# A change to a kernel

A Trainium2 kernel in Tile. Each change is traced through the code before it is run; then its result is given, and at the end why.

## The inputs

From the reference program:

~~~python
D_MODEL = 1024
BATCH = 1
SEQ = 512
DEPTH = 2
GRID_W = 64
CTX_LEN = 256
EPS = 1e-6
NA_HEADS = 8
NA_HEAD_DIM = 64
NA_WIDTH = NA_HEADS * NA_HEAD_DIM
NA_WIN_R = 8
NA_WIN_C = 16
NA_QBLOCK_C = 16
NA_KBAND_C = NA_QBLOCK_C + NA_WIN_C
POOL_WINDOWS = (2, 4, 8, 16)
POOL_GROUP = 128
POOL_WIDTH = POOL_GROUP * len(POOL_WINDOWS)
MLA_HEADS = 8
MLA_NOPE = 64
MLA_ROPE = 32
MLA_V = 64
MLA_Q_RANK = 512
MLA_KV_RANK = 256
MLA_QBLOCK = 128
ROPE_BASE = 10000.0
N_BRANCH = 3
BRANCH_W = 512
D_FF = 2816
CONV_W = 3
IN_SIZES = (NA_WIDTH, NA_WIDTH, NA_WIDTH, POOL_WIDTH, MLA_Q_RANK, MLA_KV_RANK, MLA_ROPE, N_BRANCH * D_MODEL)
IN_COLS = 3 * NA_WIDTH + POOL_WIDTH + MLA_Q_RANK + MLA_KV_RANK + MLA_ROPE + N_BRANCH * D_MODEL
kernel_name = 'hybrid_dit_na_pool_mla_block'
_drawn_inputs = setup_inputs
def setup_inputs(seed: int = 0) -> dict:
    key = jax.random.key(seed)
    ks = jax.random.split(key, 24)
    f32 = jnp.float32
    def nrm(k, shape, s):
        return jax.random.normal(k, shape, f32) * s
    def gain(k, n):
        return 1.0 + 0.05 * jax.random.normal(k, (DEPTH, n), f32)
    return {
        'x': nrm(ks[0], (BATCH, SEQ, D_MODEL), 1.0),
        'c': nrm(ks[1], (BATCH, D_MODEL), 1.0),
        'ctx': nrm(ks[2], (BATCH, CTX_LEN, D_MODEL), 1.0),
        'c_ctx': nrm(ks[3], (D_MODEL,), 1.0),
        'w_ada': nrm(ks[4], (DEPTH, D_MODEL, 6 * D_MODEL), 0.5 * D_MODEL ** -0.5),
        'b_ada': nrm(ks[5], (DEPTH, 6 * D_MODEL), 0.02),
        'norm_pre1': gain(ks[6], D_MODEL),
        'norm_post1': gain(ks[7], D_MODEL),
        'norm_pre2': gain(ks[8], D_MODEL),
        'norm_post2': gain(ks[9], D_MODEL),
        'w_in': nrm(ks[10], (DEPTH, D_MODEL, IN_COLS), D_MODEL ** -0.5),
        'na_rpb': nrm(ks[11], (DEPTH, NA_HEADS, 2 * NA_WIN_R - 1, 2 * NA_WIN_C - 1), 0.1),
        'pool_w': nrm(ks[12], (DEPTH, len(POOL_WINDOWS), POOL_GROUP, POOL_GROUP), POOL_GROUP ** -0.5),
        'pool_scale': 1.0 + 0.1 * jax.random.normal(ks[13], (DEPTH, POOL_WIDTH), f32),
        'mla_q_norm': gain(ks[14], MLA_Q_RANK),
        'w_uq': nrm(ks[15], (DEPTH, MLA_Q_RANK, MLA_HEADS * (MLA_NOPE + MLA_ROPE)), MLA_Q_RANK ** -0.5),
        'mla_kv_norm': gain(ks[16], MLA_KV_RANK),
        'w_ukv': nrm(ks[17], (DEPTH, MLA_KV_RANK, MLA_HEADS * (MLA_NOPE + MLA_V)), MLA_KV_RANK ** -0.5),
        'w_branch': nrm(ks[18], (DEPTH, N_BRANCH, BRANCH_W, D_MODEL), BRANCH_W ** -0.5),
        'w_o': nrm(ks[19], (DEPTH, D_MODEL, D_MODEL), D_MODEL ** -0.5),
        'w_up': nrm(ks[20], (DEPTH, D_MODEL, 2 * D_FF), D_MODEL ** -0.5),
        'conv_w': nrm(ks[21], (DEPTH, CONV_W, 2 * D_FF), CONV_W ** -0.5),
        'conv_b': nrm(ks[22], (DEPTH, 2 * D_FF), 0.02),
        'w_down': nrm(ks[23], (DEPTH, D_FF, D_MODEL), D_FF ** -0.5),
    }
def setup_inputs(seed=0):
    import zlib
    import numpy as np
    out = dict(_drawn_inputs(seed))
    spreads = {}
    factors = {'norm_post1': 2.743,
     'norm_post2': 2.789,
     'na_rpb': 8.0,
     'mla_q_norm': 8.0,
     'mla_kv_norm': 8.0,
     'conv_b': 5.55}
    for name, (base, spread) in spreads.items():
        noise = np.random.default_rng([zlib.crc32(name.encode()), seed]).standard_normal(out[name].shape)
        drawn = base * np.exp(spread * noise) if base else spread * noise
        out[name] = jnp.asarray(drawn.astype(out[name].dtype))
    for name, factor in factors.items():
        out[name] = (out[name] * factor).astype(out[name].dtype)
    return out
~~~

## The kernel

This version passes the check below. Parts that the changes do not touch are left out, as marked.

~~~python
import math
from contextlib import ExitStack
import concourse.bass as bass
import concourse.tile as tile
from concourse import mybir
from concourse.masks import make_identity
F32 = mybir.dt.float32
F32R = mybir.dt.float32r
AF = mybir.ActivationFunctionType
ALU = mybir.AluOpType
AX = mybir.AxisListType
PSUM = bass.MemoryType.PSUM
DRAM = bass.MemoryType.DRAM
D = 1024
KD = 8
SX = 512
SC = 256
NL = 2
EPS = 1e-6
FF = 2816
NFT = FF // 128
NEG = -1.0e30
HP = 100
BC = 704
PACE0, PACE1 = 12000.0, 6000.0
POOL_NORM = ()
# ... lines 27 to 33 stand in the diff
NWIN = 47
BIAS_OF_BLOCK = (0, 1, 1, 2)
BAND0 = (0, 8, 24, 32)
class Need:
    def __init__(self, reads=(), takes=(), at=0.0):
        self.reads, self.takes, self.at = reads, takes, at
class Sched:
    HOP = 230.0
    SLACK = 1500.0
    def __init__(self):
        self.t = 0.0
        self.ready, self.last, self.slots, self.slot_of = {}, {}, {}, {}
        self.busy = {}
        self.npool, self.by = 0, {}
        self.back, self.end = None, 0.0
    def pool(self, pool, bufs):
        return _Pool(self, pool, bufs)
    def took(self, key, bufs, name):
        sl = self.slots.setdefault(key, [])
        war = 0.0
        if len(sl) >= bufs:
            old = min(sl, key=lambda x: self.last.get(x, 0.0))
            sl.remove(old)
            war = self.last.get(old, 0.0)
        sl.append(name)
        self.ready[name] = self.last[name] = war
    def free_at(self, key, bufs):
        sl = self.slots.get(key, [])
        return 0.0 if len(sl) < bufs else min(self.last.get(x, 0.0) for x in sl) + self.HOP
    def put(self, eng, start, dur):
        q = self.busy.setdefault(eng, [])
        while len(q) > 40:
            q.pop(0)
        lo = q[0][0] if q else 0.0
        start = max(start, lo)
        for n, (a, b) in enumerate(q):
            if start + dur <= a:
                q.insert(n, (start, start + dur))
                return start + dur
            start = max(start, b)
        q.append((start, start + dur))
        return start + dur
    def op(self, eng, dur, outs, ins, late=0.0):
        t = 0.0
        for x in ins + outs:
            if x in self.ready:
                t = max(t, self.ready[x] + (120.0 if self.by.get(x) == eng else 200.0))
        e = self.end = self.put(eng, t, dur)
        for x in ins + outs:
            if x in self.ready:
                self.last[x] = max(self.last[x], e)
        for x in outs:
            if x in self.ready:
                self.ready[x], self.by[x] = e + late, eng
    def pe(self, dur, out, ins):
        for x in ins:
            if x in self.ready:
                self.t = max(self.t, self.ready[x] + self.HOP)
        if out in self.ready:
            self.t = max(self.t, self.ready[out])
        self.t += dur
        for x in ins + [out]:
            if x in self.ready:
                self.last[x] = max(self.last[x], self.t)
        if out in self.ready:
            self.ready[out], self.by[out] = self.t, "T"
    def when(self, w):
        t = w.at
        for x in w.reads:
            t = max(t, self.ready.get(x.name, 0.0) + self.HOP + self.SLACK)
        for p, tag, bufs in w.takes:
            t = max(t, p.free_at(tag, bufs))
        return t
    def step(self, u):
        w = next(u[3])
        u[2] = w if callable(w) or isinstance(w, Need) else self.t + w
    def run(self, gens):
        live = [[p, n, 0.0, g] for n, (p, g) in enumerate(gens)]
        while live:
            best = None
            for u in live + ([self.back] if self.back else []):
                w = u[2]
                if callable(w):
                    if not w():
                        continue
# ... lines 119 to 142 left out
class _Pool:
    def __init__(self, sch, pool, bufs):
        self.sch, self.pool, self.bufs = sch, pool, bufs
        sch.npool += 1
        self.id = sch.npool
    def tile(self, shape, dt, tag=None, bufs=None, name=None):
        kw = {} if bufs is None else {"bufs": bufs}
        t = self.pool.tile(shape, dt, tag=tag or name, name=name, **kw)
        self.sch.took((self.id, tag or name), bufs or self.bufs, t.name)
        return t
    def free_at(self, tag, bufs):
        return self.sch.free_at((self.id, tag), bufs or self.bufs)
class _Eng:
# ... lines 156 to 158 left out
    def __getattr__(self, op):
        f = getattr(self.eng, op)
        def call(*a, **kw):
            r = f(*a, **kw)
            outs, ins, n, psum, ptr = [], [], 0, False, 0
            for k, v in list(enumerate(a)) + list(kw.items()):
                if hasattr(v, "shape") and hasattr(v, "name"):
                    (outs if k in ("out", "accum_out", 0) else ins).append(v.name)
                    m = 1
                    for d in v.shape[1:]:
# ... lines 169 to 172 left out
            if self.key == "D":
                self.sch.op("D", 4.0 * n * kw["out"].shape[0] / DRATE, outs, ins, 2000.0)
# ... lines 175 to 185 left out
class _NC:
    def __init__(self, sch, nc):
        self.vector = _Eng(sch, "V", nc.vector)
        self.scalar = _Eng(sch, "A", nc.scalar)
        self.gpsimd = _Eng(sch, "P", nc.gpsimd)
        self.sync = _Eng(sch, "D", nc.sync)
        self.tensor = nc.tensor
def body(tc, I, out):
    sch = Sched()
    nc = _NC(sch, tc.nc)
    es = ExitStack()
    def mm(out, lhsT, rhs, start, stop):
        n = 1
        for d in rhs.shape[1:]:
            n *= d
        sch.pe(max(n, 256) * 0.4167 + 2.5 if rhs.dtype == F32R else max(n, 16) * 1.667, out.name, [lhsT.name, rhs.name])
        nc.tensor.matmul(out=out, lhsT=lhsT, rhs=rhs, start=start, stop=stop)
    def tr(out, in_):
        sch.pe(109, out.name, [in_.name])
        nc.tensor.transpose(out=out, in_=in_, identity=ident)
    const = es.enter_context(tc.tile_pool(name="const", bufs=1))
    dram = es.enter_context(tc.tile_pool(name="dram", bufs=1, space=DRAM))
    wp = sch.pool(es.enter_context(tc.tile_pool(name="wp", bufs=1)), 1)
    sm = es.enter_context(tc.tile_pool(name="sm", bufs=8))
    ad = es.enter_context(tc.tile_pool(name="ad", bufs=1))
    psum = {}
    pes = [ExitStack()]
    def psum_pools(name, nmm, n1):
        pes[0].close()
        pes[0] = ExitStack()
        psum["mm"] = sch.pool(pes[0].enter_context(tc.tile_pool(name="mm" + name, bufs=nmm, space=PSUM, reuse_waits="tile")), nmm)
        if n1:
            psum["p1"] = sch.pool(pes[0].enter_context(tc.tile_pool(name="p1" + name, bufs=n1, space=PSUM, reuse_waits="tile")), n1)
    class _P:
        def __init__(self, k):
            self.k = k
        def tile(self, *a, **kw):
            return psum[self.k].tile(*a, **kw)
        def free_at(self, tag, bufs):
            return psum[self.k].free_at(tag, bufs)
    pmm, ps1 = _P("mm"), _P("p1")
    MM, P1 = (pmm, "mm", None), (ps1, "p1", None)
    psum_pools("h", 3, 2)
    man = ExitStack()
    man.enter_context(tc.manual_schedule(engines={mybir.EngineType.PE}))
    ident = const.tile([128, 128], F32, name="ident")
    make_identity(tc.nc, ident)
    ones = const.tile([128, 128], F32, name="ones")
    nc.vector.memset(ones, 1.0)
    sel = const.tile([128, 4], F32, name="sel")
    nc.vector.memset(sel, 0.0)
    nc.vector.memset(sel[:, 0:1], 1.0)
    nc.vector.memset(sel[:, 3:4], 1.0)
    mhalf = const.tile([128, 8], F32, name="mhalf")
    nc.vector.memset(mhalf, -0.5)
    rope_c = const.tile([128, 768], F32, name="rope_c")
    xs = [dram.tile([SX, D], F32, name=f"xs{i}") for i in range(3)]
    cs = [dram.tile([SC, D], F32, name=f"cs{i}") for i in range(2)]
    moda = [dram.tile([2, 6 * D], F32, name=f"moda{i}") for i in range(NL)]
    accd = [dram.tile([8, 128, 768], F32, name=f"accd{i}") for i in range(NL)]
    gated = [dram.tile([8, 128, 768], F32, name=f"gated{i}") for i in range(NL)]
    cnt = {"lo": 0}
    def split(src, n, hi, lo, eng=None, scale=None):
        if scale is not None:
            nc.scalar.activation(out=hi, in_=src, func=AF.Copy, scale=scale)
            nc.vector.scalar_tensor_tensor(out=lo, in0=src, scalar=scale, in1=hi.bitcast(F32),
                                           op0=ALU.mult, op1=ALU.subtract)
            return
        nc.scalar.copy(out=hi, in_=src)
        cnt["lo"] += 1
        e = eng or (nc.gpsimd if cnt["lo"] % 3 == 0 else nc.vector)
        e.tensor_sub(out=lo, in0=src, in1=hi.bitcast(F32))
    class W:
        def __init__(self, src, shape, scale=None):
            self.src, self.shape, self.scale = src, shape, scale
            self.raw = self.w = None
            self.n = 1
            for s_ in shape:
                self.n *= s_
        def dma(self):
# ... lines 266 to 277 stand in the diff
                else:
                    r = lambda t: t[:, :n].rearrange("p (a k c) -> p a k c", a=self.shape[0], k=self.shape[1])
                self.w, self.whi, self.wlo = (r(hi), r(lo)), hi, lo
            return self.w
    def dense(tasks):
        ws = []
        for w, _ in tasks:
            if w is not None and w not in ws:
                ws.append(w)
        pos = {id(w): n for n, w in enumerate(ws)}
        def ahead(n):
            for m in range(n, min(n + 2, len(ws))):
                ws[m].dma()
            if n < len(ws):
                ws[n].prep()
        ahead(0)
        seen = set()
        for w, g in tasks:
            if w is not None:
                w.prep()
                if id(w) not in seen:
                    seen.add(id(w))
                    ahead(pos[id(w)] + 1)
                yield Need([w.whi, w.wlo], [MM])
            yield from g(w.w if w is not None else None)
    def parts(T):
        return [(0, SX), (SX, T)] if T > SX else [(0, T)]
    def mm3(ps, w, mov, nk, T):
        (wh, wl), (mh, ml) = w, mov
        n = 0
        for k in range(nk):
            for ww, mv in ((wh, ml), (wh, mh), (wl, mh)):
                for a, b in parts(T):
                    mm(out=ps[:, a:b], lhsT=ww[:, k, :], rhs=mv[:, k, a:b], start=n == 0, stop=n == 3 * nk - 1)
                n += 1
            if k < nk - 1:
                yield 0
    def evac(ps, hi, lo, scale=None):
        if scale is None:
            nc.scalar.copy(out=hi, in_=ps)
            nc.vector.tensor_sub(out=lo, in0=ps, in1=hi.bitcast(F32))
        else:
            nc.scalar.activation(out=hi, in_=ps, func=AF.Copy if isinstance(scale, float) else AF.Identity, scale=scale)
            nc.vector.scalar_tensor_tensor(out=lo, in0=ps, scalar=scale, in1=hi.bitcast(F32),
                                           op0=ALU.mult, op1=ALU.subtract)
    def rstd_of(ss, ss2=None):
        r = sm.tile([128, 1], F32, tag="rstd", name="rstd")
        nc.gpsimd.tensor_scalar(out=r, in0=ss, scalar1=1.0 if ss2 is None else ss2, scalar2=D * EPS,
                                op0=ALU.mult if ss2 is None else ALU.add, op1=ALU.add)
        nc.gpsimd.tensor_tensor(out=r, in0=r, in1=mhalf[:, 0:1], op=ALU.pow)
        return r
    st = const.tile([128, 8, 2], F32, name="st")
    tch = sm.tile([128, 16], F32, tag="tch", bufs=2, name="tch")
    cin = sm.tile([128, 16], F32, tag="cin", bufs=1, name="cin")
    nc.sync.dma_start(out=cin, in_=I["c2"])
    nc.scalar.activation(out=tch, in_=cin, func=AF.Tanh, scale=0.5)
    nc.vector.scalar_tensor_tensor(out=tch, in0=tch, scalar=1.0, in1=cin, op0=ALU.add, op1=ALU.mult)
    nc.vector.tensor_scalar_mul(out=st.rearrange("p k s -> p (k s)"), in0=tch, scalar1=0.5)
    def ada_end(l, ch, ps, ns):
        sec, half = ch // 2, ch % 2
        gain = {1: "norm_pre1", 2: "norm_post1", 4: "norm_pre2", 5: "norm_post2"}.get(sec)
        cols = slice(ch * 512, (ch + 1) * 512)
        bt = ad.tile([2, 512], F32, tag="adab", bufs=1, name="adab")
        nc.sync.dma_start(out=bt, in_=I["b_ada2"][l, :, cols])
        rt = ad.tile([2, 512], F32, tag="adar", bufs=1, name="adar")
        nc.vector.tensor_add(out=rt, in0=ps[0:2, :], in1=bt)
        if gain is not None:
            gt = ad.tile([2, 512], F32, tag="adag", bufs=1, name="adag")
            nc.sync.dma_start(out=gt, in_=I[gain][l, :, half * 512:(half + 1) * 512])
            nc.gpsimd.tensor_scalar(out=gt, in0=gt, scalar1=32.0, scalar2=None, op0=ALU.mult)
            add = 1.0 if sec in (1, 4) else 0.0
            nc.vector.scalar_tensor_tensor(out=rt, in0=rt, scalar=add, in1=gt, op0=ALU.add, op1=ALU.mult)
        nc.sync.dma_start(out=moda[l][0:ns, cols], in_=rt[0:ns])
    def ada_raw(l, ch, q):
        raw = wp.tile([128, 1024], F32, tag="raw", bufs=3, name="rawa")
        nc.sync.dma_start(out=raw, in_=I["w_ada"][l, ch, q])
        return raw
    def ada_back(items, pace):
        for l, ch, ns in items:
            accs = [ad.tile([128, 512], F32, tag="adacc", bufs=2, name="adacc") for _ in range(ns)]
            for q in range(4):
                raw = ada_raw(l, ch, q)
                yield Need([raw])
                for k in (2 * q, 2 * q + 1):
                    w = raw[:, (k % 2) * 512:(k % 2 + 1) * 512]
                    for s in range(ns):
                        sc = st[:, k, s:s + 1]
# ... lines 365 to 372 left out
            for s in range(ns):
                mm(out=ps[0:2, :], lhsT=sel[:, 2 * s:2 * s + 2], rhs=accs[s], start=s == 0, stop=s == ns - 1)
# ... lines 375 to 391 left out
            ps = ps1.tile([128, 512], F32, tag="p1", name="hps")
            for k in range(4):
                tr(ps[:, k * 128:(k + 1) * 128], t[:, (4 * g + k) * 128:(4 * g + k + 1) * 128])
            pv = ps.rearrange("p (k c) -> p k c", k=4)
            evac(pv, hhi[:, 4 * g:4 * g + 4, tt * 128:(tt + 1) * 128], hlo[:, 4 * g:4 * g + 4, tt * 128:(tt + 1) * 128])
    def softmax_tail(P, n, s):
        r = sm.tile([128, 1], F32, tag="rs", name="rs")
        nc.vector.reciprocal(out=r, in_=s)
        nc.vector.tensor_scalar_mul(out=P[:, :n], in0=P[:, :n], scalar1=r)
    def transpose_n(P, n):
        ps = ps1.tile([128, 512], F32, tag="p1", name="tps")
        for i in range(n):
            tr(ps[:, i * 128:(i + 1) * 128], P[:, i * 128:(i + 1) * 128])
        return ps
    def first2(w0, w1, mov, T, dst):
        ws = (w0.prep(), w1.prep())
        for _ in ws:
            dst.append(pmm.tile([128, 1024], F32, tag="mm", name="f2ps"))
        bounds = [(a, a + 256) for a in range(0, T, 256)]
        n = [0, 0]
        for a, b in bounds:
            tts = range(a // 128, b // 128)
            yield lambda: all(t in tokens for t in tts)
            yield Need(at=max(tokens[t] for t in tts) + sch.HOP)
            for q in range(2):
                (wh, wl), (mh, ml) = ws[q], mov
                c = 0
                for k in range(8):
                    for ww, mv in ((wh, ml), (wh, mh), (wl, mh)):
                        mm(out=dst[q][:, a:b], lhsT=ww[:, k, :], rhs=mv[:, k, a:b], start=c == 0, stop=c == 23)
                        c += 1
                yield 0
    tokens = {}
    def token_chain(g, tt):
        yield from g
        tokens[tt] = sch.end
    SIDES = ("left", "right")
    hes = ExitStack()
    hp = hes.enter_context(tc.tile_pool(name="hp0", bufs=1, side="left", reuse_waits="tile"))
    hhi = hp.tile([128, KD, 768], F32R, tag="hhi", name="hhi")
    hlo = hp.tile([128, KD, 768], F32R, tag="hlo", name="hlo")
    f2 = []
    with tc.tile_pool(name="pre0", bufs=1, side="right", reuse_waits="tile") as pre:
        pre = sch.pool(pre, 1)
        sel34 = pre.tile([34, 2], F32, name="sel34")
        nc.vector.memset(sel34, 0.0)
        nc.vector.tensor_copy(out=sel34[0:2], in_=ident[0:2, 0:2])
        nc.vector.tensor_copy(out=sel34[32:34], in_=ident[32:34, 32:34])
        st34 = pre.tile([128, 8, 34], F32R, name="st34")
        nc.gpsimd.memset(st34.bitcast(F32), 0.0)
        nc.vector.tensor_copy(out=st34[:, :, 0:2], in_=st)
        nc.vector.tensor_sub(out=st34[:, :, 32:34], in0=st, in1=st34[:, :, 0:2].bitcast(F32))
        adac = pre.tile([128, 3, 8], F32, name="adac")
        nc.sync.dma_start(out=adac, in_=I["ada_c"])
        nc.vector.tensor_scalar(out=adac[:, 0], in0=adac[:, 0], scalar1=32.0, scalar2=None, op0=ALU.mult)
        nc.vector.tensor_scalar(out=adac[:, 1], in0=adac[:, 1], scalar1=1.0, scalar2=None, op0=ALU.add)
        NRAW = 5
        xnt = pre.tile([128, KD, 768], F32, tag="xnt", name="xnt")
        raws, xin = {}, {}
        def raw_load(n):
            if n < 16:
                raws[n] = pre.tile([128, 1024], F32, tag="raw0", bufs=NRAW, name="raw0")
                nc.sync.dma_start(out=raws[n], in_=I["w_ada0"][n // 2, n % 2])
        def x_load(i):
            xin[i] = pre.tile([128, D], F32, tag="xt", bufs=6, name="xt")
            src, r = (I["x"], i) if i < 4 else (I["ctx"], i - 4)
            nc.sync.dma_start(out=xin[i], in_=src[r * 128:(r + 1) * 128, :])
        w0 = [W(I["w_in"][0, W_U + 3 - n], (8, 128)) for n in range(2)]
        for f, n in START:
            (raw_load, x_load, lambda n: w0[n].dma())[f](n)
        ahl, evs, col = {}, {}, {}
        def x_prep(i):
            xt = xin[i]
            ss = sm.tile([128, 1], F32, tag="ss", name="ss")
            sq = pre.tile([128, D], F32, tag="sq", name="sq")
            nc.scalar.activation(out=sq, in_=xt, func=AF.Square, accum_out=ss)
            r = rstd_of(ss)
            nc.vector.tensor_scalar_mul(out=xt, in0=xt, scalar1=r)
        def x_turn(i):
# ... lines 471 to 481 stand in the diff
                ahl[n] = hi, lo
        def ada_mm(n):
            if n >= 16:
                return
            b, q = n // 2, n % 2
            if q == 0:
                evs[b] = [ps1.tile([128, 512], F32, tag="p1", name="adaps")]
# ... lines 489 to 508 stand in the diff
            for s in range(2):
                c = slice(0, SX) if s == 0 else slice(SX, 768)
                A, B = ab[:, s:s + 1], ab[:, 2 + s:3 + s]
                nc.scalar.activation(out=hhi[:, b, c], in_=xnt[:, b, c], func=AF.Identity, scale=A, bias=B)
                nc.vector.tensor_scalar(out=xnt[:, b, c], in0=xnt[:, b, c], scalar1=A, scalar2=B, op0=ALU.mult, op1=ALU.add)
                nc.vector.tensor_sub(out=hlo[:, b, c], in0=xnt[:, b, c], in1=hhi[:, b, c].bitcast(F32))
        def u_mm(b):
            if b == 0:
                f2.extend(pmm.tile([128, 1024], F32, tag="mm", name="f2ps") for _ in range(2))
            for c in (slice(0, SX), slice(SX, 768)):
                for q in range(2):
                    wh, wl = w0[q].prep()
                    for n, (ww, mv) in enumerate(((wh, hhi), (wl, hhi), (wh, hlo))):
                        mm(out=f2[q][:, c], lhsT=ww[:, b, :], rhs=mv[:, b, c], start=b + n == 0, stop=b + n == 9)
        ada_split(0)
# ... lines 524 to 556 stand in the diff
        last = l == NL - 1
        TA = 768
        TQ = SX if last else 768
        NTT = TQ // 128
        h = (hhi, hlo)
        sA, sB = SIDES if l == 0 else SIDES[::-1]
        def pool_(st_, name, side, bufs=1):
            return sch.pool(st_.enter_context(tc.tile_pool(name=f"{name}{l}", bufs=bufs, side=side, reuse_waits="tile")), bufs)
        def win(i, scale=None):
            return W(I["w_in"][l, i], (8, 128), scale)
        if l == 0:
            nc.sync.dma_start(out=rope_c, in_=I["rope_c"])
        gn = sm.tile([128, 10], F32, tag="gn", bufs=2, name="gn")
        nc.sync.dma_start(out=gn, in_=I["gains"][l])
        qn, kvn, pscale = gn[:, 0:4], gn[:, 4:6], gn[:, 6:10]
        nc.vector.tensor_scalar_mul(out=qn, in0=qn, scalar1=ATT_SCALE)
        def gate(w, tgt):
            ps = pmm.tile([128, 1024], F32, tag="mm", name="gps")
            yield from mm3(ps, w, h, 8, TQ)
            nc.scalar.activation(out=tgt, in_=ps[:, :TQ], func=AF.Tanh, scale=0.5)
        def branch(w, o, tg):
            ps = pmm.tile([128, 1024], F32, tag="mm", name="mps")
            yield from mm3(ps, w, o, 4, TQ)
            return nc.vector.scalar_tensor_tensor(out=tg, in0=tg, scalar=1.0, in1=ps[:, :TQ], op0=ALU.add, op1=ALU.mult)
        OFF = ((16, 0, SX), (16 + SX + 16, SX, SC))
        NP = 16 + SX + 16 + (SC + 16 if not last else 0)
        strs = OFF[:1] if last else OFF
        pbe = ExitStack()
        pb = pool_(pbe, "pb", sB)
        ophi = pb.tile([128, 4, TQ], F32R, tag="ophi", name="ophi")
        oplo = pb.tile([128, 4, TQ], F32R, tag="oplo", name="oplo")
        pool_d = {}
        def pool_u(g, ps=None):
            def run(w):
                p = ps
                if p is None:
                    p = pmm.tile([128, 1024], F32, tag="mm", name="ups")
                    yield from mm3(p, w, h, 8, TQ)
                eng = nc.vector if g > 1 else nc.gpsimd
                u = pb.tile([128, 816], F32, tag="u", bufs=2, name="u")
                eng.memset(u[:, :NP], 0.0)
                for o, t0, n in strs:
                    nc.scalar.copy(out=u[:, o:o + n], in_=p[:, t0:t0 + n])
                s = u
                for step in range(g + 1):
                    s2 = pb.tile([128, 816], F32, tag="s", bufs=2, name="s")
                    eng.memset(s2[:, 0:8], 0.0)
                    eng.memset(s2[:, NP - 8:NP], 0.0)
                    if step == 0:
                        eng.tensor_add(out=s2[:, 8:NP - 8], in0=s[:, 7:NP - 9], in1=s[:, 8:NP - 8])
                    else:
                        q = 1 << (step - 1)
                        eng.tensor_add(out=s2[:, 8:NP - 8], in0=s[:, 8 - q:NP - 8 - q], in1=s[:, 8 + q:NP - 8 + q])
                    s = s2
                ic = pb.tile([128, 768], F32, tag="ic", bufs=2, name="ic")
                nc.sync.dma_start(out=ic, in_=I["icnt"][g:g + 1, :].to_broadcast([128, 768]))
                dd = pb.tile([128, 768], F32, tag="dd", bufs=2, name="dd")
                for o, t0, n in strs:
                    nc.vector.tensor_mul(out=dd[:, t0:t0 + n], in0=s[:, o:o + n], in1=ic[:, t0:t0 + n])
                    nc.vector.tensor_sub(out=dd[:, t0:t0 + n], in0=dd[:, t0:t0 + n], in1=u[:, o:o + n])
                dh = pb.tile([128, 1, TQ], F32R, tag="dh", bufs=4, name="dh")
                dl = pb.tile([128, 1, TQ], F32R, tag="dl", bufs=4, name="dl")
                split(dd[:, :TQ], TQ, dh[:, 0], dl[:, 0], nc.vector)
                pwr = pb.tile([128, 128], F32, tag="pwr", bufs=4, name="pwr")
                nc.sync.dma_start(out=pwr, in_=I["pool_w"][l, g])
                pwh = pb.tile([128, 1, 128], F32R, tag="pwh", bufs=4, name="pwh")
                pwl = pb.tile([128, 1, 128], F32R, tag="pwl", bufs=4, name="pwl")
                split(pwr, 128, pwh[:, 0], pwl[:, 0], nc.vector)
                pool_d[g] = (pwh, pwl), (dh, dl)
            return run
        def pool_mix(g):
            def run(_):
                ps = pmm.tile([128, 1024], F32, tag="mm", name="pwps")
                yield from mm3(ps, *pool_d[g], 1, TQ)
                evac(ps[:, :TQ], ophi[:, g], oplo[:, g], pscale[:, g:g + 1])
            return run
        def blk(t):
            return t.rearrange("p (b r c) -> p b r c", b=8, r=8)
        def rowm(t):
            return t.rearrange("p (r b c) -> p b r c", b=8, r=8)
        def evac_na(ps, hi, lo, T):
            evac(rowm(ps[:, :SX]), blk(hi[:, :SX]), blk(lo[:, :SX]))
            if T > SX:
                evac(ps[:, SX:T], hi[:, SX:T], lo[:, SX:T])
        qkvt = {}
        def na_proj(p, which):
            def run(w):
                T = TQ if which == "q" else TA
                ps = pmm.tile([128, 1024], F32, tag="mm", name=which + "ps")
                yield from mm3(ps, w, h, 8, T)
                if which != "v":
                    hi = na.tile([128, 768], F32R, tag="qkv", bufs=10, name=which + "h")
                    lo = na.tile([128, 768], F32R, tag="qkv", bufs=10, name=which + "l")
                    evac_na(ps, hi, lo, T)
                    qkvt[p, which] = (hi, lo)
                    return
                v = na.tile([128, 768], F32, tag="qkv", bufs=10, name="v")
                nc.scalar.copy(out=blk(v[:, :SX]), in_=rowm(ps[:, :SX]))
                nc.scalar.copy(out=v[:, SX:], in_=ps[:, SX:TA])
                qkvt[p, "v"] = v
            return run
        def na_vt(p):
            def run(_):
# ... lines 660 to 663 left out
                for i0 in range(0, 10, 4):
# ... lines 665 to 668 left out
                    nc.scalar.copy(out=vt[:, i0:i0 + n, :], in_=tp[:, :n * 128].rearrange("p (k c) -> p k c", k=n))
# ... lines 670 to 674 left out
        def na_unit(p, e, j):
# ... lines 676 to 678 left out
            rows = slice(64 * e, 64 * e + 64)
# ... lines 680 to 687 left out
            for c0 in (0, 256):
                k0 = 8 * BAND0[j] if c0 == 0 else SX
                for n, (a, b) in enumerate(((0, 1), (0, 0), (1, 0))):
                    mm(out=S[:, c0:c0 + 256], lhsT=(qh, ql)[a][rows, 128 * j:128 * j + 128],
                       rhs=(kh, kl)[b][rows, k0:k0 + 256], start=n == 0, stop=n == 2)
# ... lines 693 to 708 left out
            nc.scalar.copy(out=PT, in_=tp)
            yield Need([PT])
            for i in range(4):
                iv = 2 * j + i if i < 2 else 6 + i
                mm(out=ops[rows, j * 128:(j + 1) * 128], lhsT=vt[:, iv, rows], rhs=PT[:, i * 128:(i + 1) * 128],
# ... lines 714 to 718 left out
        def na_ctx_unit(p, e):
# ... lines 720 to 722 left out
            rows = slice(64 * e, 64 * e + 64)
            S = ps1.tile([128, 512], F32, tag="p1", name="Sc")
            for qt in range(2):
                for n, (a, b) in enumerate(((0, 1), (0, 0), (1, 0))):
                    mm(out=S[:, qt * 256:(qt + 1) * 256], lhsT=(qh, ql)[a][rows, SX + qt * 128:SX + (qt + 1) * 128],
                       rhs=(kh, kl)[b][rows, SX:768], start=n == 0, stop=n == 2)
# ... lines 729 to 742 left out
            nc.scalar.copy(out=PT, in_=tp)
            yield Need([PT], [P1])
            opc = ps1.tile([128, 512], F32, tag="p1", name="opc")
            for qt in range(2):
                for i in range(2):
                    mm(out=opc[rows, qt * 128:(qt + 1) * 128], lhsT=vt[:, 8 + i, rows],
                       rhs=PT[:, (2 * qt + i) * 128:(2 * qt + i + 1) * 128], start=i == 0, stop=i == 1)
            evac(opc[rows, 0:256], nahi[rows, p, SX:768], nalo[rows, p, SX:768])
# ... lines 751 to 814 left out
        for p in range(4):
            us = [(e, j) for e in range(2) for j in range(4)] + ([] if last else [("c", 0), ("c", 1)])
            for e, j in us:
                units.append((p, (lambda p=p, j=j: na_ctx_unit(p, j)) if e == "c" else (lambda p=p, e=e, j=j: na_unit(p, e, j))))
        def stream():
            while units:
                p = units[0][0]
                if p not in ready:
                    yield lambda p=p: p in ready
                    continue
# ... lines 825 to 844 left out
        def kr_task(w):
            ps = pmm.tile([128, 1024], F32, tag="mm", name="krps")
# ... lines 847 to 853 left out
        def c_task(key, i, T):
            def run(w):
                ps = pmm.tile([128, 1024], F32, tag="mm", name="cps")
# ... lines 857 to 868 left out
        def c_norm1(key, nt, T):
            def run(_):
# ... lines 871 to 873 left out
                for i in range(nb):
                    mm(out=ps[:, i:i + 1], lhsT=tot[:, i * 128:(i + 1) * 128], rhs=ones[:, 0:1], start=True, stop=True)
# ... lines 876 to 880 left out
                for i in range(nb):
                    rb = cr.tile([128, 128], F32, tag="rb", bufs=6, name="rb")
                    nc.gpsimd.tensor_scalar(out=rb, in0=ones, scalar1=rc[:, i:i + 1], scalar2=None, op0=ALU.mult)
                    cst[key, "rb"].append(rb)
                yield 0
            return run
        def c_norm2(key, nt, T, gg, dh, dl):
            def run(_):
                nb = T // 128
                yield Need(cst[key, "rb"], [MM])
                rs = pmm.tile([128, 1024], F32, tag="mm", name="rsps")
                for i in range(nb):
                    mm(out=rs[:, i * 128:(i + 1) * 128], lhsT=cst[key, "rb"][i], rhs=ident, start=True, stop=True)
# ... lines 894 to 927 left out
        for e, ro in ((0, 64), (1, 32)):
            kk = krt[ro:ro + 32]
            nc.scalar.copy(out=Kt[e][0][ro:ro + 32], in_=kk)
            nc.vector.tensor_sub(out=Kt[e][1][ro:ro + 32], in0=kk, in1=Kt[e][0][ro:ro + 32].bitcast(F32))
        ml = pool_(mes, "ml", sB, 2)
        V = ml.tile([128, 6, 8, 128], F32R, tag="V", bufs=1, name="V")
        def v_task(w):
            wvh, wvl = w
            for tt in range(6):
                ps = ps1.tile([128, 512], F32, tag="p1", name="vps")
                n = 0
                for k in range(2):
                    for a, b in ((ckh, wvl), (ckh, wvh), (ckl, wvh)):
                        mm(out=ps, lhsT=a[:, k, tt * 128:(tt + 1) * 128], rhs=b[:, k, :], start=n == 0, stop=n == 5)
# ... lines 942 to 947 left out
        def piece(wk, mov, nk, a, b, res):
            yield Need((), [P1])
            ps = ps1.tile([128, 512], F32, tag="p1", name="pps")
            res.append(ps[:, :b - a])
            n = 0
            for k in range(nk):
                for ww, mv in ((0, 1), (0, 0), (1, 0)):
                    mm(out=res[-1], lhsT=wk[ww][:, k, :], rhs=mov[mv][:, k, a:b], start=n == 0, stop=n == 3 * nk - 1)
# ... lines 956 to 959 left out
        def rope_task(g):
            def run(w):
                rh = ml.tile([128, TQ], F32R, tag="rh", bufs=1, name="rh")
                rl = ml.tile([128, TQ], F32R, tag="rl", bufs=1, name="rl")
                for a, b in parts(TQ):
                    ts = []
                    for q, tab in enumerate((rope_c, rope_s)):
# ... lines 967 to 970 left out
                        ts.append(t[:, :b - a])
                    nc.gpsimd.tensor_add(out=ts[0], in0=ts[0], in1=ts[1])
                    nc.scalar.copy(out=rh[:, a:b], in_=ts[0])
# ... lines 974 to 976 left out
        def pair_task(p):
            def run(w):
                for key, mov, nk, k0, T in (("k", (ckh, ckl), 2, 4, TA), ("q", (cqh, cql), 4, 0, TQ)):
                    hi = ml.tile([128, T], F32R, tag=key + "h", bufs=1, name=key + "h")
                    lo = ml.tile([128, T], F32R, tag=key + "l", bufs=1, name=key + "l")
                    for a, b in parts(T):
                        r = []
                        yield from piece((w[0][:, k0:], w[1][:, k0:]), mov, nk, a, b, r)
                        evac(r[0], hi[:, a:b], lo[:, a:b])
                    staged[key] = (hi, lo)
# ... lines 987 to 1006 left out
        def scores(hd, qp, q2):
            e = hd % 2
            kr0, kr1 = KR[e]
            S = pmm.tile([128, 1024], F32, tag="mm", name="S")
            mx = sm.tile([128, 6], F32, tag="mx", name="mxm")
            P = ml.tile([128, 768], F32, tag="P", bufs=NP_, name="P")
            if q2 is not None:
                qs = slice(qp * 256 + q2 * 128, qp * 256 + (q2 + 1) * 128)
                for n, (a, b) in enumerate(((0, 1), (0, 0), (1, 0))):
                    for c0, c1 in ((0, SX), (SX, 768)):
                        mm(out=S[:, c0:c1], lhsT=Qt[e][a][kr0:kr1, qs], rhs=Kt[e][b][kr0:kr1, c0:c1], start=n == 0, stop=n == 2)
# ... lines 1018 to 1020 left out
            else:
                for z in range(2):
                    for n, (a, b) in enumerate(((0, 1), (0, 0), (1, 0))):
                        mm(out=S[:, z * 256:(z + 1) * 256], lhsT=Qt[e][a][kr0:kr1, SX + z * 128:SX + (z + 1) * 128],
# ... lines 1025 to 1044 left out
        def apply(hd, qp):
# ... lines 1046 to 1071 left out
            for i in range(nkt):
                for t in (pth, ptl):
                    mm(out=po[:, 0:256], lhsT=V[:, k0 + i, hd, :], rhs=t[:, i, :], start=n == 0, stop=n == 2 * nkt - 1)
                    n += 1
            o1 = ml.tile([128, 256], F32, tag="o1", bufs=1, name="o1")
            nc.scalar.copy(out=o1[0:64], in_=po[64:128, 0:256])
# ... lines 1078 to 1104 left out
        mhi = mt.tile([128, KD, 768], F32R, tag="mhi", name="mhi")
        mlo = mt.tile([128, KD, 768], F32R, tag="mlo", name="mlo")
# ... lines 1107 to 1109 left out
        for p in range(4):
            nc.scalar.copy(out=omhi[:, p], in_=om[:, p])
# ... lines 1112 to 1127 left out
        with tc.tile_pool(name=f"mg{l}", bufs=2, side=sB, reuse_waits="tile") as mg_:
            mg_ = sch.pool(mg_, 2)
            def mla_merge(d):
                def m(w):
# ... lines 1132 to 1139 left out
                    late.append((d, ac))
# ... lines 1141 to 1155 left out
        with tc.tile_pool(name=f"wo{l}", bufs=1, side=sA, reuse_waits="tile") as wo:
# ... lines 1157 to 1171 left out
            def wo_task():
                G = [load_mod(l, 2, s, wo, f"m2{s}") for s in range(NTT // 4 + (NTT % 4 > 0))]
                for hf in range(2):
# ... lines 1175 to 1179 left out
                    for tt in range(NTT):
                        ps = pmm.tile([128, 1024], F32, tag="mm", name="yps")
                        n = 0
                        for k in range(8):
                            for a, b in ((mhi, ws[k][1]), (mhi, ws[k][0]), (mlo, ws[k][0])):
                                mm(out=ps[:, 0:512], lhsT=a[:, k, tt * 128:(tt + 1) * 128], rhs=b,
# ... lines 1186 to 1211 left out
        def up_task(n):
            def run(w):
                if n < 2:
                    ps = f2[n]
                else:
                    ps = pmm.tile([128, 1024], F32, tag="mm", name="ffps")
# ... lines 1218 to 1237 left out
                for hf in range(2):
# ... lines 1239 to 1243 left out
                    wd.append((wh, wl))
                gts[it] = (gh, gl, wd)
            return run
        def down(tt, its, first):
            ps = pmm.tile([128, 1024], F32, tag="mm", name="dps")
            for hf in range(2):
                n = 0
                for it in its:
                    gh, gl, wd = gts[it]
                    for a, b in ((gh, wd[hf][1]), (gh, wd[hf][0]), (gl, wd[hf][0])):
                        mm(out=ps[:, hf * 512:(hf + 1) * 512], lhsT=a[:, tt * 128:(tt + 1) * 128], rhs=b,
# ... lines 1255 to 1257 left out
            if first:
                nc.scalar.copy(out=y[:, tt], in_=ps)
# ... lines 1260 to 1269 left out
        for gi, gs in enumerate(groups):
            its = list(range(it, it + gs))
            tasks += up[2 * it:2 * it + 2]
            if pend is not None:
                tasks.append((None, down_task(pend, pend[0] == 0)))
# ... lines 1275 to 1283 left out
        with tc.tile_pool(name=f"po{l}", bufs=1, side=sA, reuse_waits="tile") as po_:
# ... lines 1285 to 1288 left out
            def end_down():
                parts3 = {}
                def half(tt, hf, its):
                    if (tt, hf) not in parts3:
                        parts3[tt, hf] = pmm.tile([128, 1024], F32, tag="mm", name="dps")
                    ps = parts3[tt, hf]
                    for it in its:
                        gh, gl, wd = gts[it]
                        for n, (a, b) in enumerate(((gh, wd[hf][1]), (gh, wd[hf][0]), (gl, wd[hf][0]))):
                            mm(out=ps[:, 0:512], lhsT=a[:, tt * 128:(tt + 1) * 128], rhs=b,
# ... lines 1299 to 1347 left out
def _arrays(i):
# ... lines 1349 to 1370 left out
    rows = np.broadcast_to(r8, (8, 8))
    qr = np.concatenate([rows.ravel()] * 2)[:, None]
    kr_ = np.concatenate([rows.ravel()] * 4)[None, :]
# ... lines 1374 to 1377 left out
    for j in (0, 1, 3):
# ... lines 1379 to 1384 left out
        rp.append(padded[:, :, rr, rc].reshape(2, 8, 128, 256))
# ... lines 1386 to 1404 left out
    ab = lambda t: np.stack([t[..., :FF].reshape(t.shape[:-1] + (NFT, 128)), t[..., FF:].reshape(t.shape[:-1] + (NFT, 128))], -2)
    wu = ab(f["w_up"]).reshape(2, 8, 128, 44, 128)
    a["w_up"] = c(wu.transpose(0, 3, 2, 1, 4).reshape(2, 44, 128, 1024))
    cw = np.concatenate([f["conv_w"], f["conv_b"][:, None, :]], 1)
    a["conv"] = c(ab(cw).reshape(2, 4, 44, 128).transpose(0, 3, 2, 1))
# ... lines 1410 to 1421 left out
    for win in (2, 4, 8, 16):
        r = []
        for L in (SX, SC):
            tt = np.arange(L)
            r.append(1.0 / (np.clip(tt + win // 2, 0, L) - np.clip(tt - win // 2, 0, L)))
        ic.append(np.concatenate(r))
    a["icnt"] = c(np.stack(ic).astype(np.float32))
    return a
def kernel(**inputs):
# ... lines 1431 to 1435 left out
    for name, a in _arrays(inputs).items():
        arrays[f"in_{name}"] = a
        I[name] = nc.dram_tensor(f"in_{name}", a.shape, mybir.dt.from_np(a.dtype), kind="ExternalInput").ap()
# ... lines 1439 to 1443 left out
~~~

## The check

Each version is built for the chip and then run in the instruction-level simulator with its race detector on. The run must end, and the outputs must be finite and agree with the reference within bounds. A version can fail by a data race, a semaphore race, a deadlock, NaN or inf, wrong values, a read of memory that it has not written, or a refusal by the build. The simulator fills memory that was never written with NaN and refuses most reads of bytes that still belong to an earlier tile. Tile gives a tile its slot at its first write; tiles of one tag take their slots in the order in which the code first writes them, while other ready work may be reordered; a deadlock over slots is found when the kernel is built.

## Change 1, to the kernel above

~~~diff
--- before.py
+++ after.py
@@ -27,7 +27,8 @@
 KGAP = 800.0
 T_PRI, S_PRI, K_PRI = 2, 0, 1
 DRATE = 360.0
-APOOL = (1, 5, 9, 13)
+APOOL = (7, 9, 11, 13)
+NF, XDVE = 3, (1, 3, 5)
 START = [(0, 0), (1, 0), (0, 1), (1, 1), (1, 2), (1, 3), (1, 4), (1, 5), (0, 2), (2, 0), (0, 3), (2, 1), (0, 4)]
 ATT_SCALE = 96 ** -0.5
 W_Q, W_K, W_V, W_U, W_CQ, W_CKV, W_KR, W_G = 0, 4, 8, 12, 16, 20, 22, 23
@@ -266,12 +267,12 @@
             if self.raw is None:
                 self.raw = wp.tile([128, 1024], F32, tag="raw", bufs=3, name="raw")
                 nc.sync.dma_start(out=self.raw[:, :self.n], in_=self.src)
-        def prep(self):
+        def prep(self, pool=wp):
             if self.w is None:
                 self.dma()
                 n = self.n
-                hi = wp.tile([128, 1024], F32R, tag="whl", bufs=4, name="whi")
-                lo = wp.tile([128, 1024], F32R, tag="whl", bufs=4, name="wlo")
+                hi = pool.tile([128, 1024], F32R, tag="whl", bufs=4, name="whi")
+                lo = pool.tile([128, 1024], F32R, tag="whl", bufs=4, name="wlo")
                 split(self.raw[:, :n], n, hi[:, :n], lo[:, :n], scale=self.scale)
                 if len(self.shape) == 2:
                     r = lambda t: t[:, :n].rearrange("p (k c) -> p k c", k=self.shape[0])
@@ -471,11 +472,12 @@
             ps = pmm.tile([128, 1024], F32, tag="mm", name="xps")
             for k in range(KD):
                 tr(ps[:, k * 128:(k + 1) * 128], xin[i][:, k * 128:(k + 1) * 128])
-            nc.scalar.copy(out=xnt[:, :, i * 128:(i + 1) * 128], in_=ps.rearrange("p (k c) -> p k c", k=KD))
+            (nc.vector.tensor_copy if i in XDVE else nc.scalar.copy)(out=xnt[:, :, i * 128:(i + 1) * 128],
+                                                                     in_=ps.rearrange("p (k c) -> p k c", k=KD))
         def ada_split(n):
-            if n < 16:
-                hi = pre.tile([128, 1024], F32R, tag="ahl", bufs=8, name="ahi")
-                lo = pre.tile([128, 1024], F32R, tag="ahl", bufs=8, name="alo")
+            if 2 * NF <= n < 16:
+                hi = pre.tile([128, 1024], F32R, tag="ahl", bufs=6, name="ahi")
+                lo = pre.tile([128, 1024], F32R, tag="ahl", bufs=6, name="alo")
                 nc.scalar.copy(out=hi, in_=raws[n])
                 (nc.gpsimd if n in APOOL else nc.vector).tensor_sub(out=lo, in0=raws[n], in1=hi.bitcast(F32))
                 raw_load(n + NRAW)
@@ -489,20 +491,26 @@
             ps = evs[b][0]
             for kk in range(4):
                 k = 4 * q + kk
+                if b < NF:
+                    mm(out=ps[0:2, 0:256], lhsT=st[:, k, :], rhs=raws[n][:, kk * 256:(kk + 1) * 256], start=k == 0, stop=k == 7)
+                    continue
                 for x, w in enumerate(ahl[n]):
                     mm(out=ps[0:34, 0:256], lhsT=st34[:, k, :], rhs=w[:, kk * 256:(kk + 1) * 256],
                        start=k + x == 0, stop=k + x == 8)
+            if b < NF:
+                raw_load(n + NRAW)
             if q:
+                rows = 2 if b < NF else 34
                 ev = pre.tile([34, 256], F32, tag="ev", bufs=2, name="ev")
-                nc.vector.tensor_copy(out=ev, in_=ps[0:34, 0:256])
-                evs[b].append(ev)
+                nc.vector.tensor_copy(out=ev[0:rows], in_=ps[0:rows, 0:256])
+                evs[b].append(ev[0:rows])
         def column(b):
             if b >= KD:
                 return
             ps, ev = evs[b]
             for z in range(2):
-                mm(out=ps[:, 256 + 2 * z:258 + 2 * z], lhsT=ev[:, z * 128:(z + 1) * 128], rhs=sel34, start=True, stop=True)
-            ab = pre.tile([128, 4], F32, tag="ab", bufs=3, name="ab")
+                mm(out=ps[:, 256 + 2 * z:258 + 2 * z], lhsT=ev[:, z * 128:(z + 1) * 128], rhs=sel34[0:ev.shape[0]], start=True, stop=True)
+            ab = pre.tile([128, 4], F32, tag="ab", bufs=4, name="ab")
             nc.vector.tensor_scalar(out=ab[:, 0:2], in0=ps[:, 256:258], scalar1=adac[:, 1, b:b + 1],
                                     scalar2=adac[:, 0, b:b + 1], op0=ALU.add, op1=ALU.mult)
             nc.vector.tensor_scalar(out=ab[:, 2:4], in0=ps[:, 258:260], scalar1=adac[:, 2, b:b + 1], scalar2=None, op0=ALU.add)
@@ -524,33 +532,34 @@
         x_prep(0)
         ada_split(1)
         x_prep(1)
+        ada_mm(0)
         x_turn(0)
-        ada_mm(0)
         x_prep(2)
+        ada_mm(1)
         x_turn(1)
         x_prep(3)
-        ada_mm(1)
+        x_prep(4)
         x_turn(2)
+        x_turn(3)
+        column(0)
         ada_split(2)
-        x_prep(4)
-        x_turn(3)
-        ada_split(3)
         x_prep(5)
+        ada_mm(2)
         x_turn(4)
         x_turn(5)
-        column(0)
-        w0[0].prep()
-        ada_mm(2)
-        w0[1].prep()
+        ada_split(3)
+        ada_mm(3)
+        w0[0].prep(pre)
         ada_split(4)
-        ada_mm(3)
+        w0[1].prep(pre)
         ada_split(5)
+        column(1)
         for b in range(KD):
             ada_mm(2 * b + 4)
             ada_mm(2 * b + 5)
-            column(b + 1)
             ada_split(2 * b + 6)
             ada_split(2 * b + 7)
+            column(b + 2)
             u_mm(b)
     sch.background(ada_back([(0, ch, 2) for ch in range(4, 12)], PACE0))
     for l in range(NL):
~~~

### Trace

1. Hunks in order.
 - Constants: `APOOL` changes to (7, 9, 11, 13). New `NF, XDVE = 3, (1, 3, 5)`.
 - `W.prep`: takes a pool argument, so tag `whl` (4 slots of 4096 bytes) can come from another pool.
 - `x_turn`: the copy PSUM to `xnt` goes to VectorE for i in 1, 3, 5. `ada_split`: skips n below 6, and tag `ahl` falls from 8 to 6 slots.
 - `ada_mm`: blocks 0 to 2 use F32 `st` and `raws[n]` directly, 2 rows instead of 34, and issue `raw_load`. `ev` is sliced by rows.
 - `column`: `sel34` sliced to the rows of `ev`. `ab` gets 4 slots.
 - The prologue and the loop are reordered. `prep(pre)` is used for `w0`.

2. Constants and `APOOL`. It is consulted only inside `ada_split`, which now acts on n = 6 to 15. Entries 7, 9, 11 and 13 lie in that range. The GpSimd subtract reads `raws[n]` and `hi`, both SBUF tiles, and writes SBUF `lo`. No PSUM operand reaches GpSimd, so this is legal.

3. `prep(pre)`. Does anything keep these tiles past the end of `pre`? `w0` is read in `u_mm` through `w0[q].prep()`, which returns `self.w` since it is already set. All `u_mm` calls stand before `sch.background`, inside the `with`. Order of first writes: `w0[0].prep(pre)` writes hi and lo, then `w0[1].prep(pre)`; four tiles for four slots, no reuse. `pre` was rebound to a `_Pool`, whose `tile` accepts `tag`, `bufs` and `name`. The default `pool=wp` is bound where `wp` already exists. Closed.

4. Space. `pre` gains 16384 bytes of `whl`, loses 8192 of `ahl`, and gains 32 for `ab`: 8224 more.
 Printed parts of `pre`: `xnt` 24576, `raw0` 20480, `xt` 24576, `sq` 4096, `ahl` 24576, `whl` 16384, `st34` 1088, `ev` 2048, small tiles 256: 118080.
 `hhi` and `hlo` 49152; `wp` 28672; `const` 4224; `ad` 10240; printed `sm` tags about 1344. Sum 211712, against about 212992 (224 KiB less 16 KiB, as the Trainium skill's SBUF page gives it).
 It fits by about 1280 bytes on the printed tags. Tags in left-out lines could add to `sm`, `ad` or `wp`, so the total cannot be formed. This stays a minor risk.

5. `x_turn` on VectorE. It copies fp32 PSUM `ps` [128, 1024], two banks, into fp32 SBUF. One PSUM input, so legal. The destination for i is `xnt[:, :, i*128:(i+1)*128]`, eight blocks by 128 tokens. i = 0 writes tokens 0 to 127, i = 3 writes 384 to 511, i = 4 writes 512 to 639, i = 5 writes 640 to 767.

6. `ada_mm`, blocks 0 to 2. `lhsT=st[:, k, :]` is [128, 2] F32, `rhs` a 256-column slice of `raws[n]`, `out` `ps[0:2, 0:256]`. start at k = 0 in n = 2b, stop at k = 7 in n = 2b+1: eight matmuls, one group. For b = 3, `k + x == 0` and `k + x == 8` are the former flags. `ev[0:rows]` is [2, 256], and `sel34[0:2]` is the identity of 2, written by the `tensor_copy` from `ident`. Operand partitions agree, 0:2 on both. The product gives [128, 2] per z into columns 256 to 259. The new `start` clears written-bits over the bank, but columns 0:256 have already been copied to `ev`, and nothing accumulates there again.

7. `raw_load` chain. `START` loads 0 to 4. `ada_mm(0)` loads 5, `ada_mm(1)` 6, `ada_mm(2)` 7, `ada_mm(3)` 8, then in trip b = 0 `ada_mm(4)` 9, `ada_mm(5)` 10, `ada_split(6)` 11, `ada_split(7)` 12. Trip b = 2 loads 15 through `ada_split(10)`. Each load comes after the reads of slot n in program order, so five slots rotate without a cycle. Every `raws[n]` is requested before its use: `ada_split(6)` follows `ada_mm(1)`.

8. `ahl`. `ada_split(6)` and `(7)` are called in trip b = 0, and `ada_mm(6)` and `(7)` in trip b = 1. Six slots hold three n. In trip b = 1 splits 8 and 9 come after `ada_mm(6)` and `(7)`, so at most four n are ever touched, with the older two already read. Reuse waits on matmuls that precede. No cycle.

9. `p1`, two slots. `evs[0]` starts at `ada_mm(0)` and ends at `column(0)`; `evs[1]` starts at `ada_mm(2)` and ends at `column(1)` before the loop; `evs[2]` at `ada_mm(4)` takes the first slot. In trip b, `column(b+2)` needs `ada_mm(2b+5)`, called just above it. At b = 6 and 7, `column(8)` and `column(9)` return at once. `u_mm(b)` needs block b of `hhi`: `column(0)` precedes trip 0, and `column(7)` runs in trip 5. No deadlock.

10. The moved `column(0)`. Does all it reads exist by then? The prologue is now `x_turn(2)`, `x_turn(3)`, `column(0)`, `ada_split(2)`, `x_prep(5)`, `ada_mm(2)`, `x_turn(4)`, `x_turn(5)`. Before, `column(0)` stood after `x_turn(5)`.
 The lines following the `ab` writes in `column` are `for s in range(2)`, with `c = slice(0, SX) if s == 0 else slice(SX, 768)`. For s = 0, `xnt[:, 0, 0:512]` has been written by turns 0 to 3. For s = 1, c is 512:768 and `nc.scalar.activation(out=hhi[:, b, c], in_=xnt[:, b, c], ...)` reads `xnt[:, 0, 512:768]`.

11. Could another writer cover those bytes? `xnt` is allocated in `pre`, with no memset among the printed lines. Its printed writers are `x_turn` and `column` itself, the latter in place after the read. By step 5, tokens 512 to 767 come only from turns 4 and 5, which are called later. Tile derives dependencies from program order, so the later copies are ordered behind these reads as write-after-read; reordering cannot put them first. The columns are read unwritten on every schedule.
 Afterwards `x_turn(4)` overwrites `xnt`, but `hhi` and `hlo` of block 0 keep what was read, and `u_mm(0)` consumes them.

12. `column(1)` and later ones follow `x_turn(5)`, so only block 0 is affected. `ab` with four slots is ample.

13. Weighing: step 10 is certain on any schedule, a read of never-written `xnt` columns on ScalarE and VectorE. The NaN fill would carry through `hhi` too, but the unwritten read comes first. The tight space of step 4 is only possible. The forecast is a failure by reading memory not yet written.

Verdict before the run: it reads memory that it has not written, or goes out of bounds (chance of passing: 3 in 100).

### Result

The version read memory that it had not written, or went out of bounds.

~~~text
RuntimeError: Attempt to read data for sbuf tensor xnt_129 (id: 19) accessed memory that's uninitialized
~~~

## Trying a fix

Steps 10 and 11 found it: `xnt_129` (id 19) in the message is the tile `xnt`, and `column(0)`, moved ahead of turns 4 and 5, reads its columns 512 to 767 unwritten. The call has to follow `x_turn(5)`; both context turns are needed.

~~~diff
--- before.py
+++ after.py
@@ -542,5 +542,4 @@
         x_turn(2)
         x_turn(3)
-        column(0)
         ada_split(2)
         x_prep(5)
@@ -548,4 +547,5 @@
         x_turn(4)
         x_turn(5)
+        column(0)
         ada_split(3)
         ada_mm(3)
~~~

All six turns now precede the first read of `xnt` by `column(0)`. `evs[0]` and `evs[1]` fill the two `p1` slots until `ada_mm(4)`, which follows `column(0)`, so no slot cycle arises; `ev` likewise has two live tiles. Allocations are unchanged, and the failing version already built and reached the simulator, so space should hold. What remains is a fault that the first one hid, such as wrong values from the F32 blocks. Chance of passing: 91 in 100.

The patched version passed the check.

The run confirms the order: with `column(0)` behind `x_turn(5)` the version passes the check; the patched version was not run on a chip. The patch cures the fault and gives up the early `column(0)`, which the change had added. "The call has to follow `x_turn(5)`" is too strong: only the loop over `s` reads `xnt`, so that loop alone could be moved there, leaving the matmuls and the `ab` writes early. "`ev` likewise has two live tiles" is false: in the code's order `column(0)` reads its `ev` before `ada_mm(3)` makes the next, and `column(1)` reads that one before `ada_mm(5)`, so one is live at a time; the two slots are enough either way.

## Why change 1 failed

A read needs an earlier write in the code's order, for Tile keeps that order between dependent accesses; before the change, the call's place behind the last turn supplied it.

A chip would be harmed (not run): `hhi` and `hlo` of block 0 would keep values made from leftover SBUF bytes for the last 256 tokens, and `u_mm(0)` uses them.

The trace in hindsight. Steps 10 and 11 decided it.

Step 8 is false in "at most four n are ever touched": splits 6 to 15 touch ten values of n, and two are live at a time, because `ada_mm(6)` and `ada_mm(7)` read theirs before splits 8 and 9. Its conclusion of no cycle is unaffected.

The byte sum of step 4 recounts to 211712, 1280 below 212992, though left-out lines could add to it. The result settles that doubt: the failing version was built and ran. The patched version keeps the pool sizes, the F32 blocks and the VectorE copies, and it passed with them together; no run tested any of these hunks alone.

To carry over. When a helper is hoisted ahead of some producer calls, list every slice it reads, down to its last loop trip, and check that each producer of that slice is called earlier.
